# A change to a kernel

A Trainium2 kernel in Tile. Each change is traced through the code before it is run; then its result is given, and at the end why.

## The inputs

From the reference program:

~~~python
D_MODEL = 1024
BATCH = 1
SEQ = 256
DEPTH = 2
HEAD_DIM = 64
NA_HEADS = 8
NA_WIDTH = NA_HEADS * HEAD_DIM
GRID_W = 64
NA_KH_MAX = 8
NA_KW = 16
NA_QCOLS = 16
NA_KCOLS = NA_QCOLS + NA_KW
SW_HEADS = 8
SW_KV_HEADS = 2
SW_GROUP = SW_HEADS // SW_KV_HEADS
SW_WIDTH = SW_HEADS * HEAD_DIM
SW_KV_WIDTH = SW_KV_HEADS * HEAD_DIM
SW_WINDOW = 128
SW_BLOCK = 128
ROT_DIM = HEAD_DIM // 4
ROPE_THETA = 500000.0
OFF_QNA = NA_WIDTH
OFF_KNA = 2 * NA_WIDTH
OFF_VNA = 3 * NA_WIDTH
OFF_QSW = OFF_VNA + SW_WIDTH
OFF_KSW = OFF_QSW + SW_KV_WIDTH
OFF_VSW = OFF_KSW + SW_KV_WIDTH
N_BRANCHES = 2
PROJ_COLS = OFF_VSW + N_BRANCHES * D_MODEL
D_FF_DENSE = 2816
N_EXPERTS = 8
TOP_K = 2
D_FF_EXPERT = 3584
N_DENSE_LAYERS = (DEPTH + 1) // 2
N_MOE_LAYERS = DEPTH // 2
DEEPNORM_ALPHA = (2 * DEPTH) ** 0.25
DEEPNORM_BETA = (8 * DEPTH) ** -0.25
LN_EPS = 1e-5
NEG_INF = -1e30
kernel_name = "hybrid_natten_swa_moe_deepnorm"
~~~

The reference program's inputs, by name, type and shape:

~~~text
x: float32 [1, 256, 1024]
emb_ln_g: float32 [1024]
emb_ln_b: float32 [1024]
w_in: float32 [2, 1024, 4352]
b_gate: float32 [2, 2048]
na_rpb: float32 [2, 8, 15, 31]
sw_sink: float32 [2, 8]
w_branch_na: float32 [2, 512, 1024]
w_branch_sw: float32 [2, 512, 1024]
w_out: float32 [2, 1024, 1024]
ln1_g: float32 [2, 1024]
ln1_b: float32 [2, 1024]
ffn_w_gate: float32 [1, 1024, 2816]
ffn_w_up: float32 [1, 1024, 2816]
ffn_w_down: float32 [1, 2816, 1024]
moe_router: float32 [1, 1024, 8]
moe_w_gate: float32 [1, 8, 1024, 3584]
moe_w_up: float32 [1, 8, 1024, 3584]
moe_w_down: float32 [1, 8, 3584, 1024]
ln2_g: float32 [2, 1024]
ln2_b: float32 [2, 1024]
~~~

## The kernel

This version passes the check below. Parts that the changes do not touch are left out, as marked.

~~~python
import math
from contextlib import ExitStack
import numpy as np
import concourse.bass as bass
import concourse.tile as tile
from concourse import mybir
from concourse.bass import ds
from concourse._compat import with_exitstack
F32 = mybir.dt.float32
F32R = mybir.dt.float32r
BF16 = mybir.dt.bfloat16
I32 = mybir.dt.int32
AF = mybir.ActivationFunctionType
OP = mybir.AluOpType
AX = mybir.AxisListType
S, D, DEPTH = 256, 1024, 2
KC = D // 128
HD = 64
NH = 8
GRID_W, NA_KW = 64, 16
PROJ = 4352
FD, FE, NE = 2816, 3584, 8
ALPHA = (2 * DEPTH) ** 0.25
EPS = 1e-5
NEG = -1e30
RPB_R, RPB_C = 15, 31
TAB = 5 * RPB_C + 64
EARLY, LAST = (1, 5), 4
PE, ACT, DVE = (mybir.EngineType.PE, mybir.EngineType.Activation, mybir.EngineType.DVE)
SA, SB = 64, 32
SLOTS = SA + SB
C_COS, C_SIN, C_SWM, C_NAM, C_TRI, C_IOTA, C_LOW, C_ID, C_END = np.cumsum(
# ... lines 33 to 45 left out
    st = np.clip(qc - NA_KW // 2, 0, GRID_W - NA_KW)
# ... lines 47 to 54 left out
def tile_encoder(ctx: ExitStack, tc: tile.TileContext, x_in, emb_g, emb_b, w_in, b_gate, na_rpb, sw_sink,
# ... lines 56 to 59 left out
    cp = ctx.enter_context(tc.tile_pool(name="consts", bufs=1))
    wp = ctx.enter_context(tc.tile_pool(name="weights", bufs=4))
    xp = ctx.enter_context(tc.tile_pool(name="xres", bufs=1))
    bp = ctx.enter_context(tc.tile_pool(name="branches", bufs=1))
    rp = ctx.enter_context(tc.tile_pool(name="route", bufs=1))
    sp = ctx.enter_context(tc.tile_pool(name="small", bufs=4))
    pp = ctx.enter_context(tc.tile_pool(name="psum", bufs=4, space=bass.MemoryType.PSUM))
    def mm_bank():
        return pp.tile([128, 512], F32, tag="mm", name="mm")
    def acc_bank(i):
        return pp.tile([128, 512], F32, tag=f"a{i}", name=f"a{i}", bufs=1)
    flip = [0]
    part = [0]
    def part_tile(shape, name, step=1, dt=F32):
        k = (part[0] + 1) % 2
        part[0] += step
        return sp.tile(shape, dt, tag=f"part{k}", name=name, bufs=1)
    def tr_bank():
        flip[0] ^= 1
        return acc_bank(2 + flip[0])
    def y_bank():
        flip[0] ^= 1
        return acc_bank(flip[0])
    xt = xp.tile([128, 2, D], F32, name="x")
# ... lines 84 to 86 left out
    pcol = cp.tile([128, 96], F32, name="pcol")
    ident = cp.tile([128, 128], F32, name="ident")
# ... lines 89 to 91 left out
    cst = cp.tile([128, C_ID - C_TRI], F32, name="cst")
# ... lines 93 to 95 left out
    sinks = cp.tile([128, DEPTH, NH], F32, name="sinks")
    def late_loads():
        nc.sync.dma_start(cst, consts_in[:, C_TRI:C_ID])
        nc.sync.dma_start(sinks, sw_sink.rearrange("l h -> (l h)").partition_broadcast(128))
    ones = rp.tile([128, 128], BF16, name="ones")
    pool.memset(ones, 1.0)
    def warm(n):
        ps = mm_bank().rearrange("p (a b) -> p a b", a=4)
        for _ in range(n):
            pe.matmul(ps, ones, ones[:, None, :].to_broadcast([128, 4, 128]), start=True, stop=True)
    eps = cp.tile([128, 1], F32, name="eps")
    dve.memset(eps, EPS)
    hold = []
    def hold_back(n, a, v):
        hold[:] = [n, a.ins, v.ins]
# ... lines 111 to 115 left out
    only_extra = [None]
    def raw_tile(room=None, dt=F32):
        turn[0] += 1
        if room is None and rooms:
            p, tag, bufs = rooms[turn[0] % len(rooms)]
            return p.tile([128, 2048], dt, tag=tag, name="raw", **bufs)
        if room:
            return extra[0].tile([128, 2048], dt, tag="xraw", name="xraw")
        return wp.tile([128, 2048], dt, tag="raw", name="raw")
    def split_tile(name):
        nth[0] += 1
        if nth[0] // 2 % 4 == 3:
            return wp.tile([128, 2048], F32R, tag=name + "4", name=name, bufs=1)
        return wp.tile([128, 2048], F32R, tag=name, name=name, bufs=3)
    def load_w(src, a, b, loads=1, splits=1):
# ... lines 131 to 135 left out
        behind, after = hold and hold[0] <= 0, hold[1:]
# ... lines 137 to 153 left out
        return hi, lo
    def load_raw(src, a, b, loads=1):
        raw = raw_tile(only_extra[0])[:, :a * b].rearrange("p (a b) -> p a b", a=a)
        for i in range(0, a, a // loads):
            nc.sync.dma_start(raw[:, i:i + a // loads], src[:, i:i + a // loads])
        return raw
    def mm3(o, lh, ll, rh, rl, first, last):
        pe.matmul(o, lh, rh, start=first, stop=False)
        pe.matmul(o, lh, rl, start=False, stop=False)
        pe.matmul(o, ll, rh, start=False, stop=last)
    sq = []
    def ln_stats(v):
        st = sp.tile([128, 2, 6], F32, name="bnst")
        mv = sp.tile([128, 2], F32, name="bnmv")
        rs = sp.tile([128, 1], F32, name="bnrs")
        for i in range(2):
            dve.bn_stats(st[:, i], v[:, i * 512:(i + 1) * 512])
        dve.bn_aggr(mv, st)
        sq[:] = [act.activation(rs, mv[:, 1:2], AF.Sqrt, bias=eps)]
        return mv[:, 0:1], rs
    def ln_norm(v, stats):
        mean, rs = stats
        dve.reciprocal(rs, rs)
        return sq[0], dve.tensor_scalar(v, v, mean, rs, op0=OP.subtract, op1=OP.mult)
    def bcast(v, eng=pool):
        g = xp.tile([128, D], F32, tag="gb", name="gb", bufs=1)
        eng.dma_start(g, v.partition_broadcast(128))
        return g
    def ln_apply(x, g, bsrc, eng):
        for t in range(2):
            eng.tensor_mul(x[:, t], x[:, t], g)
        b = bcast(bsrc)
        for t in range(2):
            eng.tensor_add(x[:, t], x[:, t], b)
    def ln_col(ln, c):
        return pcol[:, ln * 16 + c:ln * 16 + c + 1], pcol[:, ln * 16 + 8 + c:ln * 16 + 9 + c]
    def new_xT():
        return (xp.tile([128, KC, S], F32R, tag="xTh", name="xTh"),
                xp.tile([128, KC, S], F32R, tag="xTl", name="xTl"))
    def to_xT(x, ln, t, hi, lo, full=None, mid=None):
        tk = slice(t * 128, (t + 1) * 128)
# ... lines 195 to 220 left out
    def finish(x, accs, t, free):
        for n in range(2):
            sl = x[:, t, n * 512:(n + 1) * 512]
            dve.scalar_tensor_tensor(sl, sl, ALPHA, accs[2 * t + n], op0=OP.mult, op1=OP.add)
        a, v = ln_norm(x[:, t], ln_stats(x[:, t]))
        if t:
            hold_back(free, a, v)
    def mixer(l, xh, xl, rest, x, mp, close_attention, early):
        ap = open_pool("att%d" % l, 1, "right")
        win = w_in[l].rearrange("(c p) n -> p c n", p=128)
        att = ap.tile([128, C_TRI], F32, name="att")
# ... lines 232 to 234 left out
        nam = att[:, C_NAM:C_TRI]
        def load_cols(c0, n):
            return [load_w(win[:, kh * 4:kh * 4 + 4, c0:c0 + n], 4, n) for kh in range(2)]
        def proj_x(ws, n, t, evict, between=None):
            ps = mm_bank()[:, :n]
            tk = slice(t * 128, (t + 1) * 128)
            with ExitStack() as es:
                for c in range(KC):
                    wh, wl = ws[c // 4]
                    if between and c == 2:
                        es.enter_context(tc.manual_schedule(engines={PE}))
                        between()
                    mm3(ps, xh[:, c, tk], xl[:, c, tk], wh[:, c % 4], wl[:, c % 4], c == 0, c == 7)
            return evict(t, ps)
        def proj_w(c0, evict):
            wh, wl = load_w(win[:, :, c0:c0 + 256], 8, 256)
            ps = mm_bank().rearrange("p (m s) -> p m s", m=2)
            for m in range(2):
                for c in range(KC):
                    cs = slice(m * 128, (m + 1) * 128)
                    mm3(ps[:, m], wh[:, c, cs], wl[:, c, cs], xh[:, c], xl[:, c], c == 0, c == 7)
            evict(ps)
        qksw = ap.tile([128, 2, 10, HD], F32, tag="qksw", name="qksw")
        vsw = ap.tile([128, 2, 2, HD], F32, name="vsw")
        vna = ap.tile([128, 2, NH, HD], F32, name="vna")
        qkT = ap.tile([128, 2, 4, S], F32, tag="qkT", name="qkT")
        qsT = ap.tile([128, 4, S], F32, name="qsT")
        ksT = ap.tile([128, 2, S], F32, name="ksT")
        gates = [mp.tile([128, 2, S], F32, tag="gm", name="gate", bufs=8) for _ in range(8)]
        def ev_kv(t, ps):
            act.activation(qksw[:, t, 8:10].rearrange("p h d -> p (h d)"), ps[:, :128], AF.Copy)
            return act.activation(vsw[:, t].rearrange("p h d -> p (h d)"), ps[:, 128:256], AF.Copy)
        def ev_q(t, ps):
            act.activation(qksw[:, t, 0:8].rearrange("p h d -> p (h d)"), ps, AF.Copy, scale=0.125)
        def ev_vna(t, ps):
            return act.activation(vna[:, t].rearrange("p h d -> p (h d)"), ps, AF.Copy)
# ... lines 271 to 295 left out
        rope = ap.tile([128, 3, 2, 10, 8], F32, tag="pt", name="rope", bufs=2)
# ... lines 297 to 303 left out
        kdup = ap.tile([128, 2, 2, 2, HD], F32, tag="pt", name="kdup", bufs=2)
# ... lines 305 to 314 left out
        def backward(v):
            return v.rearrange("p k (b s) -> p (k b) s", s=64)[:, :, ::-1]
        def scores(qT, kT, sc, add, sink):
# ... lines 318 to 324 left out
            nm = sp.tile([128, 4], F32, name="nm")
            sc4 = sc.rearrange("p i t s -> p (i t) s")
            den = sp.tile([128, 4], F32, name="den")
            rec = sp.tile([128, 4], F32, name="rec")
# ... lines 329 to 336 left out
            if sink is not None:
                es = sp.tile([128, 4], F32, name="es")
# ... lines 339 to 344 left out
        def attend(sc, v, yh, yl, rev=False):
            pts = []
            for i in range(2):
# ... lines 348 to 351 left out
                pt = ap.tile([128, 2, S], F32, tag="pt", name="pt", bufs=2)
# ... lines 353 to 357 left out
            def out():
                yb = y_bank()[:, :S]
                for kc in range(2):
                    for i in range(2):
                        pe.matmul(yb[i * 64:(i + 1) * 64], v(kc, i), pts[i][:, kc], start=kc == 0, stop=kc == 1)
                act.activation(yh, yb, AF.Copy)
                dve.tensor_sub(yl, yb, yh)
            return out
        sw = bp.tile([128, 2, 4, S], F32R, tag="br0", name="sw")
        na = bp.tile([128, 2, 4, S], F32R, tag="br1", name="na")
        swh, swl, nah, nal = sw[:, 0], sw[:, 1], na[:, 0], na[:, 1]
        def sw_scores(c):
            sc = ap.tile([128, 2, 2, S], F32, tag="sc", name="sc", bufs=3)
            scores(qsT[:, c], ksT[:, c // 2], sc, swm, sinks[:, l, 2 * c:2 * c + 2, None])
            return lambda: attend(sc, lambda kc, i: vsw[:, kc, c // 2], swh[:, c], swl[:, c])
        def na_table(h):
            tab = xp.tile([128, 4, TAB], F32, tag="gb", name="tab", bufs=1)
            for r in range(2):
                off = ((l * NH + h) * RPB_R + 5 - r) * RPB_C + 15 - 63
                pool.dma_start(tab[r * 64:(r + 1) * 64],
                               bass.AP(tensor=na_rpb.tensor, offset=na_rpb.offset + off,
                                       ap=[[1, 64], [RPB_R * RPB_C, 4], [1, TAB]]))
            return tab
        def na_bias(c, tab):
            if c:
                sc = ap.tile([128, 2, 2, S], F32, tag="sc", name="nb", bufs=3)
            else:
                sc = ap.tile([128, 2, 2, S], F32, tag="qksw", name="nb0")
            for qt in range(2):
                h = 2 * (c % 2)
                v = tab[:, h:h + 2, 62 * (1 - qt):62 * (1 - qt) + 157]
                v = bass.AP(tensor=v.tensor, offset=v.offset, ap=[v.ap[0], v.ap[1], [RPB_C, 4], [1, 64]])
                pool.tensor_add(sc[:, :, qt].rearrange("p i (k c) -> p i k c", k=4), v,
                                nam[:, None, None, :].to_broadcast([128, 2, 4, 64]))
            return sc
        def na_scores(c, sc):
            scores(qkT[:, 0, c], qkT[:, 1, c], sc, None, None)
            return lambda: attend(sc, lambda kc, i: vna[:, kc, 2 * c + i], nah[:, c], nal[:, c], True)
        def ev_qk(c):
            o = qkT[:, c // 2, 2 * (c % 2):2 * (c % 2) + 2]
            if c >= 2:
                return lambda ps: act.activation(o, ps, AF.Copy)
            return lambda ps: act.activation(o.rearrange("p k (b s) -> p (k b) s", s=64), backward(ps), AF.Copy,
                                             scale=0.125)
        def ev_gate(j):
            def ev(ps):
                for m in range(2):
                    b, g = divmod(2 * j + m, 8)
                    act.activation(gates[g][:, b], ps[:, m], AF.Identity,
                                   bias=pcol[:, 64 + l * 16 + 2 * j + m:65 + l * 16 + 2 * j + m])
            return ev
# ... lines 409 to 425 left out
        for n in range(2):
            ws = [load_w(wb[l].rearrange("(c p) n -> p c n", p=128)[:, :, n * 512:(n + 1) * 512], 4, 512)
                  for wb in (w_bna, w_bsw)]
            for mi in range(4):
# ... lines 430 to 439 left out
                mg = mp.tile([128, 2, S], F32R, tag="gm", name="merged", bufs=8)
# ... lines 441 to 446 left out
        def product(t, n, c):
            tk = slice(t * 128, (t + 1) * 128)
            wh, wl = wos[n][c // 4]
            mm3(accs[2 * t + n], merged[c][:, 0, tk], merged[c][:, 1, tk], wh[:, c % 4], wl[:, c % 4], c == 0, c == 7)
# ... lines 451 to 456 left out
        with tc.manual_schedule(engines={PE}):
# ... lines 458 to 466 left out
    def open_pool(name, bufs, side):
        es = ExitStack()
        p = es.enter_context(tc.tile_pool(name=name, bufs=bufs, side=side, reuse_waits="tile"))
        pools[name] = es
        return p
    def dense_ffn(x, xh, xl, rest, fp, early):
        wg = ffn_g[0].rearrange("(c p) n -> p c n", p=128)
        wu = ffn_u[0].rearrange("(c p) n -> p c n", p=128)
        wd = ffn_d[0].rearrange("(c p) n -> p c n", p=128)
        accs = [acc_bank(i) for i in range(4)]
        NJ = FD // 256
        def load_gu(j):
            return [load_w(w[:, :, j * 256:(j + 1) * 256], 8, 256) for w in (wg, wu)]
        def new_h():
            return (fp.tile([128, 2, S], F32R, name="hh", bufs=4), fp.tile([128, 2, S], F32R, name="hl", bufs=4))
        def first():
# ... lines 483 to 486 left out
            for t in range(2):
# ... lines 488 to 496 left out
                h = fp.tile([128, S], F32, name="h", bufs=3)
# ... lines 498 to 510 left out
        def gate_up(j):
            ws = load_gu(j)
            hh, hl = new_h()
            for m in range(2):
                cs = slice(m * 128, (m + 1) * 128)
                ps = mm_bank().rearrange("p (b s) -> p b s", b=2)
                for b, (wh, wl) in enumerate(ws):
                    for c in range(KC):
                        mm3(ps[:, b], wh[:, c, cs], wl[:, c, cs], xh[:, c], xl[:, c], c == 0, c == 7)
                h = fp.tile([128, S], F32, name="h", bufs=3)
                act.activation(h, ps[:, 0], AF.Silu)
                dve.tensor_mul(h, h, ps[:, 1])
                act.activation(hh[:, m], h, AF.Copy)
                dve.tensor_sub(hl[:, m], h, hh[:, m])
            return hh, hl
        def load_d(j):
            return load_w(wd[:, 2 * j:2 * j + 2], 2, 1024)
        def down(j, t, h, d):
            tk = slice(t * 128, (t + 1) * 128)
            (hh, hl), (dh, dl) = h, d
            for n in range(2):
                ns = slice(n * 512, (n + 1) * 512)
                for m in range(2):
                    mm3(accs[2 * t + n], hh[:, m, tk], hl[:, m, tk], dh[:, m, ns], dl[:, m, ns],
                        j == 0 and m == 0, j == NJ - 1 and m == 1)
        steps = first()
        hs = [next(steps)]
# ... lines 538 to 559 left out
    def early(ln):
        nxt[:] = new_xT()
        yield to_xT(xt, ln, 0, *nxt)
    def rest(ln, g, b):
        def part():
            out = to_xT(xt, ln, 1, *xT)
            if ln == 0:
                return lambda: ln_apply(xt, bcast(g, nc.sync), b, pool)
            hold_back(0, *out)
            ln_apply(xt, bcast(g), b, pool)
            return out[0]
        return part
    ln_norm(xt[:, 0], ln_stats(xt[:, 0]))
    nxt[:] = new_xT()
    with tc.manual_schedule(engines={PE, ACT, DVE}):
# ... lines 575 to 579 left out
    with tc.tile_pool(name="mix0", bufs=1) as mp:
        mixer(0, *xT, rest(0, emb_g, emb_b), xt, mp, lambda ap: pools["att0"].close(), early(1))
    xT = list(nxt)
    with tc.tile_pool(name="ffn0", bufs=1) as fp:
# ... lines 584 to 586 left out
    def prefetch_room(ap):
        pools["att1"].close()
        extra.append(open_pool("wextra", 7, "right"))
        ctx.push(pools["wextra"])
        rt["wr"] = wr = xp.tile([128, KC, 32], F32, tag="gb", name="wr", bufs=1)
        pool.memset(wr, 0.0)
        pool.dma_start(wr[:, :, 0:NE], router[0].rearrange("(c p) e -> p c e", p=128))
    trib = rp.tile([128, 128], BF16, name="trib")
    pool.tensor_copy(trib, tri)
    lg = rp.tile([128, 2, NE], F32, name="lg")
    rank = rp.tile([128, 2, NE], F32, name="rank")
    Ab = rp.tile([128, 2, NE], BF16, name="Ab")
    A = rp.tile([128, 2, NE], F32, name="A")
    pos = rp.tile([128, 2, NE], F32, name="pos")
    cnt_f = rp.tile([128, NE], F32, name="cnt_f")
    def route(t):
        tk = slice(t * 128, (t + 1) * 128)
        if not t:
            rt["xth"] = bp.tile([128, 2, D], F32R, tag="br0", name="xth")
            rt["xtl"] = bp.tile([128, 2, D], F32R, tag="br1", name="xtl")
            rt["xfull"] = xp.tile([128, KC, S], F32, tag="xTh", name="xfull")
# ... lines 608 to 613 left out
        ps = mm_bank()
# ... lines 615 to 620 left out
        ps = mm_bank()[:, :128]
# ... lines 622 to 625 left out
        this = lg[:, t, :, None].to_broadcast([128, NE, NE])
        other = lg[:, t, None, :].to_broadcast([128, NE, NE])
        dve.tensor_tensor(eq, other, this, op=OP.is_equal)
        dve.tensor_tensor(gt, other, this, op=OP.is_gt)
# ... lines 630 to 635 left out
        ps = mm_bank()
# ... lines 637 to 647 left out
    with tc.tile_pool(name="mix1", bufs=1, reuse_waits="tile") as mp:
        mixer(1, *xT, rest(2, ln2_g[0], ln2_b[0]), xt, mp, prefetch_room, routed)
    ep = ctx.enter_context(tc.tile_pool(name="moe", bufs=1, reuse_waits="tile"))
    xth, xtl = rt["xth"], rt["xtl"]
    def route_weights():
        oh = [ep.tile([128, 2, NE], F32, name=f"oh{i}") for i in range(2)]
        v = [ep.tile([128, 2], F32, name=f"v{i}") for i in range(2)]
        tmp = ep.tile([128, 2, NE], F32, name="rt_tmp")
        for i in range(2):
            dve.tensor_scalar(oh[i], rank, float(i), None, op0=OP.is_equal)
            dve.tensor_mul(tmp, oh[i], lg)
            dve.reduce_sum(v[i], tmp, axis=AX.X)
        w1 = ep.tile([128, 2], F32, name="w1")
        e2 = v[1]
        dve.tensor_sub(e2, v[1], v[0])
        act.activation(e2, e2, AF.Exp)
        dve.tensor_scalar(w1, e2, 1.0, None, op0=OP.add)
        dve.reciprocal(w1, w1)
        dve.tensor_mul(e2, e2, w1)
        comb = ep.tile([128, 2, NE], F32, name="comb")
        dve.tensor_mul(comb, oh[0], w1[:, :, None].to_broadcast([128, 2, NE]))
        dve.tensor_mul(tmp, oh[1], e2[:, :, None].to_broadcast([128, 2, NE]))
        dve.tensor_add(comb, comb, tmp)
        return comb
    FIXED = 2
    RANK_AT = [3, 0, 4, 1, 2, 5]
    WIDE = [True] * FIXED + [r < 3 for r in RANK_AT]
    def take_turns(comb):
        n, own = NE - FIXED, slice(FIXED, NE)
        who = ep.tile([128, n], I32, name="who")
        cap, left = (ep.tile([128, NE], F32, name=v) for v in ("cap", "left"))
        cmax = ep.tile([128, 1], F32, name="cmax")
        cmi = ep.tile([128, 1], I32, name="cmi")
        c = cnt_f[:, own]
        this, other = c[:, :, None].to_broadcast([128, n, n]), c[:, None, :].to_broadcast([128, n, n])
        g, q = (ep.tile([128, n, n], F32, name="turn%d" % i) for i in range(2))
        dve.tensor_tensor(q, other, this, op=OP.is_equal)
        dve.tensor_tensor(g, other, this, op=OP.is_gt)
        dve.tensor_tensor(q, q, low[:, own, own], op=OP.mult)
        dve.tensor_add(g, g, q)
        rk = ep.tile([128, n], F32, name="turn_rk")
        dve.tensor_reduce(rk, g, axis=AX.X, op=OP.add)
        for i, r in enumerate(RANK_AT):
            dve.tensor_scalar(g[:, i], rk, float(r), None, op0=OP.is_equal)
        res = []
        for k, v in enumerate((pos, comb)):
            o = ep.tile([128, 2, NE], F32, name="turn_v%d" % k)
            dve.tensor_copy(o[:, :, 0:FIXED], v[:, :, 0:FIXED])
            for t in range(2):
                dve.tensor_mul(q, g, v[:, t, None, own].to_broadcast([128, n, n]))
                dve.tensor_reduce(o[:, t, own], q, axis=AX.X, op=OP.add)
            res.append(o)
        dve.tensor_mul(q, g, iota[:, None, FIXED - 1:NE - 1].to_broadcast([128, n, n]))
        at = ep.tile([128, n], F32, name="turn_at")
        dve.tensor_reduce(at, q, axis=AX.X, op=OP.add)
        dve.tensor_copy(who, at)
        dve.memset(cap, float(SLOTS))
        dve.tensor_scalar(cap[:, own], rk, sum(WIDE) - FIXED - 0.5, float(SB), op0=OP.is_lt, op1=OP.mult)
        dve.tensor_scalar(cap[:, own], cap[:, own], float(SA), None, op0=OP.add)
        dve.tensor_sub(left, cnt_f, cap)
        dve.reduce_max(cmax, left, axis=AX.X)
        dve.tensor_scalar(cmi, cmax, float(SLOTS), None, op0=OP.add)
        return res[0], res[1], who, cap, cmi
    def gather(S_sel, n, bank=lambda c2: mm_bank()):
        gx = xp.tile([128, KC, 256], F32, tag="xTh", name="gx")[:, :, :n]
        pss = {}
        def token_tile(c2, t):
            if not t:
                pss[c2] = bank(c2).rearrange("p (c s) -> p c s", c=2)[:, :, :n]
            for i in range(2):
                c = 2 * c2 + i
                for k, src in enumerate((xth, xtl)):
                    pe.matmul(pss[c2][:, i], src[:, t, c * 128:(c + 1) * 128], S_sel[:, t], start=i + k + t == 0,
                              stop=i + k + t == 3)
        def out(c2):
            g, b = ln_col(3, 2 * c2)
            act.activation(gx[:, 2 * c2], pss[c2][:, 0], AF.Identity, bias=b, scale=g)
            g, b = ln_col(3, 2 * c2 + 1)
            dve.tensor_scalar(gx[:, 2 * c2 + 1], pss[c2][:, 1], g, b, op0=OP.mult, op1=OP.add)
        def step(c2):
            for t in range(2):
                token_tile(c2, t)
            out(c2)
        return gx, [lambda c2=c2: step(c2) for c2 in range(KC // 2)], (token_tile, out)
    def select(S_sel, sl, pcols, ts=(0, 1)):
        for t in ts:
            dve.tensor_scalar(S_sel[:, t, sl], iota, pcols(t), None, op0=OP.is_equal)
    SLICES = [(0, 1024), (1024, 1024), (2048, 1024), (3072, 512)]
    LASTJ = len(SLICES) - 1
    pack = {}
    def new_pack():
        pk = xp.tile([128, 2, 256], F32, tag="gb", name="pack", bufs=1)
        pool.tensor_copy(pk[:, 1, 0:128].rearrange("p (a s) -> p a s", a=2),
                         iota[:, None, 0:SA].to_broadcast([128, 2, SA]))
        pool.tensor_copy(pk[:, 1, 128:256].rearrange("p (a s) -> p a s", a=4),
                         iota[:, None, SA:SLOTS].to_broadcast([128, 4, SB]))
        pack["hbT"], pack["rows"] = pk[:, 0], pk[:, 1]
    def expert_start(pcols, wide=True):
        S2 = part_tile([128, 2, 256], "S2", dt=F32R)
        na = 1 + wide
        for t in range(2):
            dve.tensor_scalar(S2[:, t, 0:128 * na], pack["rows"][:, 0:128 * na], pcols(t), None, op0=OP.is_equal)
        ps = mm_bank().rearrange("p (a s) -> p a s", a=2)
        for a in range(na):
            for t in range(2):
                pe.transpose(ps[:, a, t * 128:(t + 1) * 128], S2[:, t, a * 128:(a + 1) * 128].bitcast(F32), ident)
        ST = ep.tile([128, 2, S], F32R, name="ST")
        dve.tensor_copy(ST[:, 0:na], ps[:, 0:na])
        return ST
    def gate_up(wg, wu, gx, j, between=None, wide=True):
        c0, W = SLICES[j]
        nk, H = 2048 // W, W // 2
        A, B = [], mm_bank() if wide else None
        for b, w in enumerate((wg, wu)):
            A.append(mm_bank())
            if wide:
                outB = B[:, b * 256:b * 256 + W // 4].rearrange("p (m f) -> p m f", f=128)
            for kk in range(KC // nk):
                wt = load_raw(w[:, kk * nk:(kk + 1) * nk, c0:c0 + W], nk, W)
                wq = wt.rearrange("p k (h m s f) -> p k h s m f", h=2, s=2, f=128)
                for k in range(nk):
                    c = kk * nk + k
                    first, last = c == 0, c == KC - 1
                    for i in range(4):
                        pe.matmul(A[b][i * 32:i * 32 + 32, 0:H], gx[:, c, i % 2 * 32:i % 2 * 32 + 32],
                                  wt[:, k, i // 2 * H:i // 2 * H + H], start=first, stop=last)
                    for i in range(4 if wide else 0):
                        pe.matmul(outB[i * 32:i * 32 + 32], gx[:, c, SA:SLOTS], wq[:, k, i // 2, i % 2],
                                  start=first, stop=last)
            if b == 0 and between:
                between()
        ha = part_tile([128, 512], "eh")[:, 0:H]
        act.activation(ha, A[0][:, 0:H], AF.Silu)
        dve.tensor_mul(ha, ha, A[1][:, 0:H])
        if not wide:
            return ha,
        hb = ep.tile([128, 256], F32, name="hb")[:, 0:W // 4]
        act.activation(hb, B[:, 0:W // 4], AF.Silu)
        dve.tensor_mul(hb, hb, B[:, 256:256 + W // 4])
        return ha, hb
    def h_turn(h, tiles=None):
        if tiles is None:
            tiles = ep.tile([128, 512], F32, name="haT"), pack["hbT"]
        out = []
        for i, v in enumerate(h):
            n = v.shape[1]
            ps = mm_bank()[:, 0:n]
            for m in range(n // 128):
                pe.transpose(ps[:, m * 128:(m + 1) * 128], v[:, m * 128:(m + 1) * 128], ident)
            hT = tiles[i][:, 0:n]
            if i:
                dve.tensor_copy(hT, ps)
            else:
                act.activation(hT, ps, AF.Copy)
            out.append(hT)
        return out
    def downA(hT, yA, m, wt, ns, first, last):
        for i in range(4):
            pe.matmul(yA[i * 32:i * 32 + 32], hT[0][:, m * 128 + i * 32:m * 128 + i * 32 + 32], wt[i // 2][:, ns],
                      start=first, stop=last)
    def downB(hT, yB, m, wt, ns, first, last):
        for i in range(4):
            pe.matmul(yB[i * 32:i * 32 + 32], hT[1][:, m * 128 + i * 32:m * 128 + i * 32 + 32], wt[i][:, ns],
                      start=first, stop=last)
    def down(wd, hT, yb, j, between=()):
        between = list(between)
        c0, W = SLICES[j]
        k0, nh = c0 // 128, W // 256
        tiles = []
        NS = [slice(0, 512), slice(512, 1024)]
        for m in range(nh):
            wt = load_raw(wd[:, k0 + m:k0 + m + nh + 1:nh], 2, 1024)
            tiles.append([wt[:, i] for i in range(2)])
            for n in range(2):
                downA(hT, yb[n], m, tiles[m], NS[n], j == 0 and m == 0, j == LASTJ and m == nh - 1)
            if m % 2:
                quarters = [tiles[m - 1][0], tiles[m][0], tiles[m - 1][1], tiles[m][1]]
                for n in range(len(yb) - 2):
                    downB(hT, yb[2 + n], m // 2, quarters, NS[n], j == 0 and m == 1, j == LASTJ and m == nh - 1)
            if between:
                between.pop(0)()
    def expert_out(yb, n, ys):
        y = raw_tile(only_extra[0], F32R).rearrange("p (a f) -> p a f", a=4)
        for a in range(len(yb) // 2):
            act.activation(y[:, 2 * a], yb[2 * a + n], AF.Copy)
            dve.tensor_sub(y[:, 2 * a + 1], yb[2 * a + n], y[:, 2 * a])
        ys.append(y[:, 0:len(yb)])
    def scatter(ST, ys, ccols, t, n):
        ns = slice(n * 512, (n + 1) * 512)
        tk = slice(t * 128, (t + 1) * 128)
        ps = mm_bank()
        k = ys[n].shape[1]
        for i in range(k):
            pe.matmul(ps, ST[:, i // 2, tk], ys[n][:, i], start=i == 0, stop=i == k - 1)
        dve.scalar_tensor_tensor(xt[:, t, ns], ps, ccols(t), xt[:, t, ns], op0=OP.mult, op1=OP.add)
    def expert_end(ST, ys, ccols):
        for n in range(2):
            for t in range(2):
                scatter(ST, ys, ccols, t, n)
    st = rp.tile([128, 2, 2, 6], F32, name="out_st")
    mv = rp.tile([128, 2, 2], F32, name="out_mv")
    sd = rp.tile([128, 2], F32, name="out_sd")
    nm = rp.tile([128, 1], F32, name="out_nm")
    def out_part(n):
        for t in range(2):
            dve.bn_stats(st[:, t, n], xt[:, t, n * 512:(n + 1) * 512])
    def out_stats():
        for t in range(2):
            dve.bn_aggr(mv[:, t], st[:, t])
        act.activation(sd, mv[:, :, 1], AF.Sqrt, bias=eps)
        dve.reciprocal(sd, sd)
        dve.scalar_tensor_tensor(nm, mv[:, 1, 0:1], -1.0, sd[:, 1:2], op0=OP.mult, op1=OP.mult)
    def last_down(wd, hT, yb, ST, ccols):
        k0 = SLICES[LASTJ][0] // 128
        ys = []
        for n in range(2):
            dw = load_raw(wd[:, k0:k0 + 4, n * 512:(n + 1) * 512], 4, 512, 1 + n)
            w = [dw[:, i] for i in range(4)]
            for m in range(2):
                downA(hT, yb[n], m, (w[m], w[2 + m]), slice(None), False, m == 1)
                if n and m == 0:
                    for t in range(2):
                        scatter(ST, ys, ccols, t, 0)
            if len(yb) > 2:
                downB(hT, yb[2 + n], 0, w, slice(None), False, True)
            expert_out(yb, n, ys)
        out_part(0)
        for t in range(2):
            scatter(ST, ys, ccols, t, 1)
            dve.bn_stats(st[:, t, 1], xt[:, t, 512:])
    mgv = moe_g[0].rearrange("e (c p) n -> p e c n", p=128)
    muv = moe_u[0].rearrange("e (c p) n -> p e c n", p=128)
    mdv = moe_d[0].rearrange("e (c p) n -> p e c n", p=128)
    turns = []
    def pair_select(Sp, pi, ts=(0, 1)):
        for i in range(2):
            e = 2 * pi + i
            src = turns[0] if turns else pos
            select(Sp, slice(i * 128, (i + 1) * 128), lambda t: src[:, t, e:e + 1], ts)
    def pair_start(pi):
        Sp = ep.tile([128, 2, 256], F32R, name="Sp")
        pair_select(Sp, pi)
        gx, steps, _ = gather(Sp, 256)
        return Sp, gx, steps
# ... lines 892 to 894 left out
    Sp = ep.tile([128, 2, 256], F32R, name="Sp")
    gx, _, (gather_tile, gather_out) = gather(Sp, 256, acc_bank)
    with tc.manual_schedule(engines={PE}):
        steps = route(1)
# ... lines 899 to 914 left out
    pair = Sp, gx, None
# ... lines 916 to 919 left out
    late = None
    ends = []
    for e in range(NE):
        Sp, gx, _ = pair
        hs = slice(e % 2 * 128, e % 2 * 128 + 128)
        wide = WIDE[e]
        if e < FIXED:
            wg, wu, wd = (w[:, e] for w in (mgv, muv, mdv))
        else:
            it = nc.values_load(turns[2][0:1, e - FIXED:e - FIXED + 1], engines=[mybir.EngineType.SP], min_val=0, max_val=NE - 1,
                                skip_runtime_bounds_check_because="a sum with one term, the index of an expert")
            wg, wu, wd = (w[:, ds(it, 1)].rearrange("p e c n -> p (e c) n") for w in (mgv, muv, mdv))
        for j in range(LASTJ + 1):
            final = e == NE - 1 and j == LASTJ
            held = []
            def turn_late(held=held, late=late, final=final):
                if late:
                    held.append(late[0]())
            with ExitStack() as es:
                if e == j == 0:
                    es.enter_context(tc.manual_schedule(engines={PE}))
                h = gate_up(wg, wu, gx[:, :, hs], j, turn_late, wide)
# ... lines 942 to 950 left out
            if final:
                last_t = ep.tile([128, 512], F32, tag="Sp", name="hT")
                pair = []
                steps = [lambda: None, lambda: pair.append(h_turn(h, (last_t[:, 0:256], last_t[:, 256:384])))]
            if late:
                late[1](held[0], steps)
            if j == 1:
                ST = expert_start(lambda t: turns[0][:, t, e:e + 1], wide)
            if j == 0:
                yb = [acc_bank(n) for n in range(4 if wide else 2)]
            def late_down(hT, between, e=e, j=j, wd=wd, ST=ST if j else None, yb=yb, final=final):
                ccols = lambda t: turns[1][:, t, e:e + 1]
                if final:
                    return last_down(wd, pair[0], yb, ST, ccols)
                down(wd, hT, yb, j, between)
                if j == LASTJ:
                    ys = []
                    for n in range(2):
                        expert_out(yb, n, ys)
                    ends.append(lambda: expert_end(ST, ys, ccols))
            late = (lambda h=h: h_turn(h)), late_down
    with tc.manual_schedule(engines={PE}):
        late[1](None, [])
    out_stats()
# ... lines 975 to 978 left out
    _, _, _, cap, cmi = turns
    cnt = nc.values_load(cmi[0:1, 0:1], min_val=0, max_val=S)
    with tc.If(cnt > SLOTS):
        only_extra[0] = True
# ... lines 983 to 985 left out
        with tc.For_i(0, -(-(S - SA) // SLOTS), 1):
            dve.tensor_scalar(pos, pos, -float(SLOTS), None, op0=OP.add)
            with tc.For_i(0, NE, 1) as e:
                pe_col = ep.tile([128, 2, 1], F32, name="pe_col")
                ce_col = ep.tile([128, 2, 1], F32, name="ce_col")
                dve.tensor_copy(pe_col, pos[:, :, ds(e, 1)])
                dve.tensor_copy(ce_col, comb[:, :, ds(e, 1)])
                Sp = ep.tile([128, 2, 256], F32R, name="Sp")
# ... lines 994 to 997 left out
                wg, wu, wd = (w[:, ds(e, 1)].rearrange("p e c n -> p (e c) n") for w in (mgv, muv, mdv))
                ST = expert_start(lambda t: pe_col[:, t])
                yb = [acc_bank(n) for n in range(4)]
                for j in range(LASTJ + 1):
                    hT = h_turn(gate_up(wg, wu, gx, j))
                    down(wd, hT, yb, j)
                ys = []
                for n in range(2):
                    expert_out(yb, n, ys)
                expert_end(ST, ys, lambda t: ce_col[:, t])
        for n in range(2):
            out_part(n)
        out_stats()
    ov = out[0].rearrange("(t p) d -> p t d", p=128)
    with tc.manual_schedule(engines={ACT, DVE}):
# ... lines 1013 to 1024 left out
_INS = ["x", "emb_ln_g", "emb_ln_b", "w_in", "b_gate", "na_rpb", "sw_sink", "w_branch_na", "w_branch_sw", "w_out",
        "ln1_g", "ln1_b", "ffn_w_gate", "ffn_w_up", "ffn_w_down", "moe_router", "moe_w_gate", "moe_w_up",
        "moe_w_down", "ln2_g", "ln2_b"]
_OUTS = [((1, S, D), "float32")]
def kernel(**inputs):
# ... lines 1030 to 1042 left out
    for name in _INS + ["pcol", "consts"]:
        a = laid[name] if name in laid else _np.ascontiguousarray(inputs[name])
        arrays[f"in_{name}_dram"] = a
        args.append(nc.dram_tensor(f"in_{name}_dram", a.shape, _mybir.dt.from_np(a.dtype), kind="ExternalInput").ap())
    for i, (shape, dtype) in enumerate(_OUTS):
        dt = _mybir.dt.from_np(_np.dtype(dtype))
        args.append(nc.dram_tensor(f"out_{i}_dram", shape, dt, kind="ExternalOutput").ap())
# ... lines 1050 to 1054 left out
~~~

## The check

Each version is built for the chip and then run in the instruction-level simulator with its race detector on. The run must end, and the outputs must be finite and agree with the reference within bounds. A version can fail by a data race, a semaphore race, a deadlock, NaN or inf, wrong values, a read of memory that it has not written, or a refusal by the build. The simulator fills memory that was never written with NaN and refuses most reads of bytes that still belong to an earlier tile. Tile gives a tile its slot at its first write; tiles of one tag take their slots in the order in which the code first writes them, while other ready work may be reordered; a deadlock over slots is found when the kernel is built. The race detector takes semaphore waits and drains, with what follows from them, as order. Queue order serves between TensorE's matmuls and transposes, except in the row-tile case below; on another engine it does not order a compute instruction's write after an earlier compute instruction's read, whatever the distance. It also counts as data races, when nothing orders them, two engines on one PSUM bank and 32-partition quadrant, reads included; two matmuls from different row tiles of one tiling mode into one bank and quadrant; and two Pool instructions in which different Q7 cores both read or both write the same 16 partitions, the cores being counted from each operand's start partition. A wait on an engine's compute instruction covers its earlier compute instructions. Most reads of SBUF or PSUM bytes last written under another tensor's name are refused, padding included.

## Change 1, to the kernel above

~~~diff
--- before.py
+++ after.py
@@ -26,7 +26,7 @@
 RPB_R, RPB_C = 15, 31
 TAB = 5 * RPB_C + 64
 EARLY, LAST = (1, 5), 4
-PE, ACT, DVE = (mybir.EngineType.PE, mybir.EngineType.Activation, mybir.EngineType.DVE)
+PE, ACT, DVE, SP = (mybir.EngineType.PE, mybir.EngineType.Activation, mybir.EngineType.DVE, mybir.EngineType.SP)
 SA, SB = 64, 32
 SLOTS = SA + SB
 C_COS, C_SIN, C_SWM, C_NAM, C_TRI, C_IOTA, C_LOW, C_ID, C_END = np.cumsum(
@@ -736,148 +736,120 @@
     LASTJ = len(SLICES) - 1
     pack = {}
     def new_pack():
-        pk = xp.tile([128, 2, 256], F32, tag="gb", name="pack", bufs=1)
-        pool.tensor_copy(pk[:, 1, 0:128].rearrange("p (a s) -> p a s", a=2),
+        pk = xp.tile([128, 256], F32, tag="gb", name="pack", bufs=1)
+        pool.tensor_copy(pk[:, 0:128].rearrange("p (a s) -> p a s", a=2),
                          iota[:, None, 0:SA].to_broadcast([128, 2, SA]))
-        pool.tensor_copy(pk[:, 1, 128:256].rearrange("p (a s) -> p a s", a=4),
+        pool.tensor_copy(pk[:, 128:256].rearrange("p (a s) -> p a s", a=4),
                          iota[:, None, SA:SLOTS].to_broadcast([128, 4, SB]))
-        pack["hbT"], pack["rows"] = pk[:, 0], pk[:, 1]
+        pack["rows"] = pk
     def expert_start(pcols, wide=True):
-        S2 = part_tile([128, 2, 256], "S2", dt=F32R)
+        S2 = part_tile([128, 2, 256], "S2")
         na = 1 + wide
         for t in range(2):
             dve.tensor_scalar(S2[:, t, 0:128 * na], pack["rows"][:, 0:128 * na], pcols(t), None, op0=OP.is_equal)
-        ps = mm_bank().rearrange("p (a s) -> p a s", a=2)
+        ps = tr_bank().rearrange("p (a s) -> p a s", a=2)
         for a in range(na):
             for t in range(2):
-                pe.transpose(ps[:, a, t * 128:(t + 1) * 128], S2[:, t, a * 128:(a + 1) * 128].bitcast(F32), ident)
-        ST = ep.tile([128, 2, S], F32R, name="ST")
+                pe.transpose(ps[:, a, t * 128:(t + 1) * 128], S2[:, t, a * 128:(a + 1) * 128], ident)
+        ST = ep.tile([128, 2, S], F32, name="ST")
         dve.tensor_copy(ST[:, 0:na], ps[:, 0:na])
         return ST
-    def gate_up(wg, wu, gx, j, between=None, wide=True):
+    def gate_up(wg, wu, gx, j, wide=True):
         c0, W = SLICES[j]
-        nk, H = 2048 // W, W // 2
+        nk, Q = 2048 // W, W // 4
         A, B = [], mm_bank() if wide else None
         for b, w in enumerate((wg, wu)):
             A.append(mm_bank())
-            if wide:
-                outB = B[:, b * 256:b * 256 + W // 4].rearrange("p (m f) -> p m f", f=128)
+            sets = [A[b][:, 0:Q], A[b][:, Q:2 * Q]] + ([B[:, b * 256:b * 256 + Q]] if wide else [])
             for kk in range(KC // nk):
                 wt = load_raw(w[:, kk * nk:(kk + 1) * nk, c0:c0 + W], nk, W)
-                wq = wt.rearrange("p k (h m s f) -> p k h s m f", h=2, s=2, f=128)
                 for k in range(nk):
                     c = kk * nk + k
-                    first, last = c == 0, c == KC - 1
-                    for i in range(4):
-                        pe.matmul(A[b][i * 32:i * 32 + 32, 0:H], gx[:, c, i % 2 * 32:i % 2 * 32 + 32],
-                                  wt[:, k, i // 2 * H:i // 2 * H + H], start=first, stop=last)
-                    for i in range(4 if wide else 0):
-                        pe.matmul(outB[i * 32:i * 32 + 32], gx[:, c, SA:SLOTS], wq[:, k, i // 2, i % 2],
-                                  start=first, stop=last)
-            if b == 0 and between:
-                between()
-        ha = part_tile([128, 512], "eh")[:, 0:H]
-        act.activation(ha, A[0][:, 0:H], AF.Silu)
-        dve.tensor_mul(ha, ha, A[1][:, 0:H])
-        if not wide:
-            return ha,
-        hb = ep.tile([128, 256], F32, name="hb")[:, 0:W // 4]
-        act.activation(hb, B[:, 0:W // 4], AF.Silu)
-        dve.tensor_mul(hb, hb, B[:, 256:256 + W // 4])
-        return ha, hb
-    def h_turn(h, tiles=None):
-        if tiles is None:
-            tiles = ep.tile([128, 512], F32, name="haT"), pack["hbT"]
+                    for s, out in enumerate(sets):
+                        for q in range(4):
+                            pe.matmul(out[q * 32:q * 32 + 32], gx[:, c, s * 32:s * 32 + 32],
+                                      wt[:, k, q * Q:(q + 1) * Q], start=c == 0 and s != 1, stop=c == KC - 1 and s != 0)
+        n = 3 if wide else 2
+        h = part_tile([128, 512], "eh")[:, 0:2 * Q]
+        act.activation(h, A[0][:, 0:2 * Q], AF.Silu)
+        dve.tensor_mul(h, h, A[1][:, 0:2 * Q])
+        parts = [(h, 2)]
+        if wide:
+            hb = ep.tile([128, 256], F32, name="hb")[:, 0:Q]
+            act.activation(hb, B[:, 0:Q], AF.Silu)
+            dve.tensor_mul(hb, hb, B[:, 256:256 + Q])
+            parts.append((hb, 1))
+        return parts
+    def h_turn(parts):
+        hT = ep.tile([128, 768], F32, name="hT", bufs=2)
         out = []
-        for i, v in enumerate(h):
-            n = v.shape[1]
-            ps = mm_bank()[:, 0:n]
-            for m in range(n // 128):
-                pe.transpose(ps[:, m * 128:(m + 1) * 128], v[:, m * 128:(m + 1) * 128], ident)
-            hT = tiles[i][:, 0:n]
-            if i:
-                dve.tensor_copy(hT, ps)
-            else:
-                act.activation(hT, ps, AF.Copy)
-            out.append(hT)
+        at = 0
+        for v, n in parts:
+            N = v.shape[1]
+            nb = N // n // 32
+            dve.transpose(hT[:, at:at + N], v.rearrange("p (s f b) -> p s b f", s=n, f=32))
+            out += [hT[:, at + i * 32 * nb:at + (i + 1) * 32 * nb].rearrange("p (b s) -> p b s", b=nb)
+                    for i in range(n)]
+            at += N
         return out
-    def downA(hT, yA, m, wt, ns, first, last):
-        for i in range(4):
-            pe.matmul(yA[i * 32:i * 32 + 32], hT[0][:, m * 128 + i * 32:m * 128 + i * 32 + 32], wt[i // 2][:, ns],
-                      start=first, stop=last)
-    def downB(hT, yB, m, wt, ns, first, last):
-        for i in range(4):
-            pe.matmul(yB[i * 32:i * 32 + 32], hT[1][:, m * 128 + i * 32:m * 128 + i * 32 + 32], wt[i][:, ns],
-                      start=first, stop=last)
-    def down(wd, hT, yb, j, between=()):
+    def down(wd, hT, yb, j, between=(), final=False):
         between = list(between)
         c0, W = SLICES[j]
-        k0, nh = c0 // 128, W // 256
-        tiles = []
-        NS = [slice(0, 512), slice(512, 1024)]
-        for m in range(nh):
-            wt = load_raw(wd[:, k0 + m:k0 + m + nh + 1:nh], 2, 1024)
-            tiles.append([wt[:, i] for i in range(2)])
+        nb = W // 128
+        for m in range(nb):
+            if m % 2 == 0:
+                wt = load_raw(wd[:, c0:c0 + W].rearrange("e (p b) n -> p (e b) n", b=nb)[:, m:m + 2], 2, 1024,
+                              1 + (final and m + 2 == nb))
+            w = wt[:, m % 2]
+            first, last = j == m == 0, j == LASTJ and m == nb - 1
             for n in range(2):
-                downA(hT, yb[n], m, tiles[m], NS[n], j == 0 and m == 0, j == LASTJ and m == nh - 1)
-            if m % 2:
-                quarters = [tiles[m - 1][0], tiles[m][0], tiles[m - 1][1], tiles[m][1]]
-                for n in range(len(yb) - 2):
-                    downB(hT, yb[2 + n], m // 2, quarters, NS[n], j == 0 and m == 1, j == LASTJ and m == nh - 1)
-            if between:
+                for s in range(2):
+                    r = n * 64 + s * 32
+                    pe.matmul(yb[0][r:r + 32], hT[s][:, m], w[:, n * 512:(n + 1) * 512], start=first, stop=last)
+            if len(yb) > 1:
+                for q in range(4):
+                    pe.matmul(yb[1][q * 32:q * 32 + 32, 0:256], hT[2][:, m], w[:, q * 256:(q + 1) * 256],
+                              start=first, stop=last)
+            if between and m % 2:
                 between.pop(0)()
-    def expert_out(yb, n, ys):
-        y = raw_tile(only_extra[0], F32R).rearrange("p (a f) -> p a f", a=4)
-        for a in range(len(yb) // 2):
-            act.activation(y[:, 2 * a], yb[2 * a + n], AF.Copy)
-            dve.tensor_sub(y[:, 2 * a + 1], yb[2 * a + n], y[:, 2 * a])
-        ys.append(y[:, 0:len(yb)])
-    def scatter(ST, ys, ccols, t, n):
-        ns = slice(n * 512, (n + 1) * 512)
+    def expert_out(yb):
+        y = ep.tile([128, 768], F32, name="y")
+        act.activation(y[:, 0:512], yb[0], AF.Copy)
+        if len(yb) > 1:
+            dve.tensor_copy(y[:, 512:768], yb[1][:, 0:256])
+        return y[:, 0:512 + 256 * (len(yb) - 1)]
+    def scatter(ST, y, ccols, t):
         tk = slice(t * 128, (t + 1) * 128)
-        ps = mm_bank()
-        k = ys[n].shape[1]
-        for i in range(k):
-            pe.matmul(ps, ST[:, i // 2, tk], ys[n][:, i], start=i == 0, stop=i == k - 1)
-        dve.scalar_tensor_tensor(xt[:, t, ns], ps, ccols(t), xt[:, t, ns], op0=OP.mult, op1=OP.add)
-    def expert_end(ST, ys, ccols):
+        wide = y.shape[1] > 512
+        pss = [tr_bank() for _ in range(2)]
         for n in range(2):
-            for t in range(2):
-                scatter(ST, ys, ccols, t, n)
+            r = slice(n * 64, n * 64 + 64)
+            pe.matmul(pss[n], ST[r, 0, tk], y[r, 0:512], start=True, stop=not wide)
+        for q in range(4 if wide else 0):
+            r = slice(q * 32, q * 32 + 32)
+            pe.matmul(pss[q // 2][:, q % 2 * 256:q % 2 * 256 + 256], ST[r, 1, tk], y[r, 512:768], start=False,
+                      stop=q % 2 == 1)
+        for n in range(2):
+            ns = slice(n * 512, (n + 1) * 512)
+            dve.scalar_tensor_tensor(xt[:, t, ns], pss[n], ccols(t), xt[:, t, ns], op0=OP.mult, op1=OP.add)
+    def expert_end(ST, y, ccols):
+        for t in range(2):
+            scatter(ST, y, ccols, t)
     st = rp.tile([128, 2, 2, 6], F32, name="out_st")
     mv = rp.tile([128, 2, 2], F32, name="out_mv")
     sd = rp.tile([128, 2], F32, name="out_sd")
     nm = rp.tile([128, 1], F32, name="out_nm")
-    def out_part(n):
-        for t in range(2):
+    def out_part(t):
+        for n in range(2):
             dve.bn_stats(st[:, t, n], xt[:, t, n * 512:(n + 1) * 512])
-    def out_stats():
-        for t in range(2):
-            dve.bn_aggr(mv[:, t], st[:, t])
-        act.activation(sd, mv[:, :, 1], AF.Sqrt, bias=eps)
-        dve.reciprocal(sd, sd)
-        dve.scalar_tensor_tensor(nm, mv[:, 1, 0:1], -1.0, sd[:, 1:2], op0=OP.mult, op1=OP.mult)
-    def last_down(wd, hT, yb, ST, ccols):
-        k0 = SLICES[LASTJ][0] // 128
-        ys = []
-        for n in range(2):
-            dw = load_raw(wd[:, k0:k0 + 4, n * 512:(n + 1) * 512], 4, 512, 1 + n)
-            w = [dw[:, i] for i in range(4)]
-            for m in range(2):
-                downA(hT, yb[n], m, (w[m], w[2 + m]), slice(None), False, m == 1)
-                if n and m == 0:
-                    for t in range(2):
-                        scatter(ST, ys, ccols, t, 0)
-            if len(yb) > 2:
-                downB(hT, yb[2 + n], 0, w, slice(None), False, True)
-            expert_out(yb, n, ys)
-        out_part(0)
-        for t in range(2):
-            scatter(ST, ys, ccols, t, 1)
-            dve.bn_stats(st[:, t, 1], xt[:, t, 512:])
+    def out_stats(t):
+        dve.bn_aggr(mv[:, t], st[:, t])
+        act.activation(sd[:, t:t + 1], mv[:, t, 1:2], AF.Sqrt, bias=eps)
+        dve.reciprocal(sd[:, t:t + 1], sd[:, t:t + 1])
+        if t:
+            dve.scalar_tensor_tensor(nm, mv[:, 1, 0:1], -1.0, sd[:, 1:2], op0=OP.mult, op1=OP.mult)
     mgv = moe_g[0].rearrange("e (c p) n -> p e c n", p=128)
     muv = moe_u[0].rearrange("e (c p) n -> p e c n", p=128)
-    mdv = moe_d[0].rearrange("e (c p) n -> p e c n", p=128)
     turns = []
     def pair_select(Sp, pi, ts=(0, 1)):
         for i in range(2):
@@ -924,21 +896,19 @@
         hs = slice(e % 2 * 128, e % 2 * 128 + 128)
         wide = WIDE[e]
         if e < FIXED:
-            wg, wu, wd = (w[:, e] for w in (mgv, muv, mdv))
+            wg, wu, wd = mgv[:, e], muv[:, e], moe_d[0, e:e + 1]
         else:
-            it = nc.values_load(turns[2][0:1, e - FIXED:e - FIXED + 1], engines=[mybir.EngineType.SP], min_val=0, max_val=NE - 1,
+            it = nc.values_load(turns[2][0:1, e - FIXED:e - FIXED + 1], engines=[SP], min_val=0, max_val=NE - 1,
                                 skip_runtime_bounds_check_because="a sum with one term, the index of an expert")
-            wg, wu, wd = (w[:, ds(it, 1)].rearrange("p e c n -> p (e c) n") for w in (mgv, muv, mdv))
+            wg, wu = (w[:, ds(it, 1)].rearrange("p e c n -> p (e c) n") for w in (mgv, muv))
+            wd = moe_d[0, ds(it, 1)]
         for j in range(LASTJ + 1):
             final = e == NE - 1 and j == LASTJ
-            held = []
-            def turn_late(held=held, late=late, final=final):
-                if late:
-                    held.append(late[0]())
             with ExitStack() as es:
                 if e == j == 0:
                     es.enter_context(tc.manual_schedule(engines={PE}))
-                h = gate_up(wg, wu, gx[:, :, hs], j, turn_late, wide)
+                h = gate_up(wg, wu, gx[:, :, hs], j, wide)
+            hT = h_turn(h)
             if e == 0 and j == 1:
                 comb = route_weights()
                 turns += take_turns(comb)
@@ -949,29 +919,26 @@
             if j == 1 and ends:
                 ends.pop()()
             if final:
-                last_t = ep.tile([128, 512], F32, tag="Sp", name="hT")
-                pair = []
-                steps = [lambda: None, lambda: pair.append(h_turn(h, (last_t[:, 0:256], last_t[:, 256:384])))]
+                act.activation(sd[:, 0:1], eps, AF.Sqrt)
             if late:
-                late[1](held[0], steps)
+                late(steps)
             if j == 1:
                 ST = expert_start(lambda t: turns[0][:, t, e:e + 1], wide)
             if j == 0:
-                yb = [acc_bank(n) for n in range(4 if wide else 2)]
-            def late_down(hT, between, e=e, j=j, wd=wd, ST=ST if j else None, yb=yb, final=final):
+                yb = [acc_bank(n) for n in range(1 + wide)]
+            def late(between, e=e, j=j, hT=hT, wd=wd, ST=ST if j else None, yb=yb, final=final):
                 ccols = lambda t: turns[1][:, t, e:e + 1]
-                if final:
-                    return last_down(wd, pair[0], yb, ST, ccols)
-                down(wd, hT, yb, j, between)
+                down(wd, hT, yb, j, between, final)
                 if j == LASTJ:
-                    ys = []
-                    for n in range(2):
-                        expert_out(yb, n, ys)
-                    ends.append(lambda: expert_end(ST, ys, ccols))
-            late = (lambda h=h: h_turn(h)), late_down
+                    y = expert_out(yb)
+                    if not final:
+                        return ends.append(lambda: expert_end(ST, y, ccols))
+                    for t in range(2):
+                        scatter(ST, y, ccols, t)
+                        out_part(t)
+                        out_stats(t)
     with tc.manual_schedule(engines={PE}):
-        late[1](None, [])
-    out_stats()
+        late(())
     gbf = raw_tile(False)
     gf, bf = gbf[:, :D], gbf[:, D:]
     pool.dma_start(gf, ln2_g[1].partition_broadcast(128))
@@ -995,19 +962,16 @@
                 gx, steps, _ = gather(Sp[:, :, 0:128], 128)
                 for step in steps:
                     step()
-                wg, wu, wd = (w[:, ds(e, 1)].rearrange("p e c n -> p (e c) n") for w in (mgv, muv, mdv))
+                wg, wu = (w[:, ds(e, 1)].rearrange("p e c n -> p (e c) n") for w in (mgv, muv))
+                wd = moe_d[0, ds(e, 1)]
                 ST = expert_start(lambda t: pe_col[:, t])
-                yb = [acc_bank(n) for n in range(4)]
+                yb = [acc_bank(n) for n in range(2)]
                 for j in range(LASTJ + 1):
-                    hT = h_turn(gate_up(wg, wu, gx, j))
-                    down(wd, hT, yb, j)
-                ys = []
-                for n in range(2):
-                    expert_out(yb, n, ys)
-                expert_end(ST, ys, lambda t: ce_col[:, t])
-        for n in range(2):
-            out_part(n)
-        out_stats()
+                    down(wd, h_turn(gate_up(wg, wu, gx, j)), yb, j)
+                expert_end(ST, expert_out(yb), lambda t: ce_col[:, t])
+        for t in range(2):
+            out_part(t)
+            out_stats(t)
     ov = out[0].rearrange("(t p) d -> p t d", p=128)
     with tc.manual_schedule(engines={ACT, DVE}):
         for t, n in ((1, 1), (0, 0), (0, 1), (1, 0)):
~~~

### Trace

**Step 1. The hunks.**
- Constants: adds the name `SP`.
- `new_pack`: `pk` becomes [128, 256], tag `gb`; `pack["hbT"]` goes.
- `expert_start`: `S2` and `ST` become F32; the PSUM tile moves from `mm` to `tr_bank()` (`a2`/`a3`).
- `gate_up`: new `sets` layout in banks `A[0]`, `A[1]`, `B`; new start flags; `between` removed.
- `h_turn`: `dve.transpose` into `hT` [128, 768], bufs=2, in place of PE transposes.
- `down`: new weight view; outputs in `yb[0]` (`a0`) and `yb[1]` (`a1`).
- `expert_out`: one tile `y` [128, 768].
- `scatter`: matmuls over 64 and 32 partitions into two `tr_bank()` tiles.
- `out_part`, `out_stats`: per token tile; `last_down` and `mdv` removed.
- Main loop: `wd` from `moe_d`, `hT = h_turn(h)` at once, a `Sqrt` into `sd[:, 0:1]`, new `late`.
- Overflow loop: the same helpers, `yb` of two banks.

**Step 2. `gate_up`: do the start flags clear an open sum?**
For j=0, W=1024, nk=2, Q=256; for j=3, W=512, nk=4, Q=128.
At c=0, s=0 has start set and writes `A[b][q*32:q*32+32, 0:256]`. The Trainium skill, PSUM page, states that such a matmul clears the bits of the whole bank on the quadrants written. Then s=1 has `start=c == 0 and s != 1` false, finds columns 256:512 clear and overwrites. For c=1 to 7 both column sets accumulate.
In `B`, b=0 runs c=0 to 7 in columns 0:Q. Then b=1 starts at column 256 and clears bits only, after the first sum is complete; the data stay for `act.activation(hb, B[:, 0:Q], AF.Silu)`.
All operands span 128 partitions, so only column tiles are involved. A wide call takes three `mm` tiles of four. The flags hold.

**Step 3. `h_turn` and `down`: do the features line up?**
`h[q*32+r, s*Q+col]` holds slot s*32+r, feature q*Q+col.
For j=0, part `(h, 2)`: N=512, nb=8. The view `"p (s f b) -> p s b f"` gives col = f*8+b. A 32×32 block transpose leaves in `hT[s][q*32+f, b, r]` the feature q*256+f*8+b = (q*32+f)*8+b.
The weight view `"e (p b) n -> p (e b) n"` with b=8 puts row p*8+b on partition p. These agree.
For j=3: N=256, nb=4, feature q*128+f*4+b = p*4+b, and `nb = W // 128` = 4. `hb` gives N=Q and the same nb, at offset 512 (j=0) or 256 (j=3), ending at 768 or 384.
Input and output of the transpose are SBUF and start at partition 0. The Trainium skill does not say whether the builder accepts a strided four-dimensional input here, so a refusal remains possible.
Rows of `yb[0]`: r = 0, 32, 64, 96 for (n, s) = (0,0), (0,1), (1,0), (1,1). Each quadrant has its own start at j=m=0. `yb[1]` quadrant q holds slots 64 to 95 for output columns q*256 onward. Each quadrant carries one group from j=0 to j=3.

**Step 4. Slots: does any tag wait on itself?**
`hT`, bufs=2: trip j writes `hT(j)`, then `late(steps)` reads `hT(j-1)`. `hT(j+1)` takes the slot of `hT(j-1)`, whose readers were traced in trip j. No cycle.
`a0`: expert e+1 first writes it in `late` at its j=1; `expert_out` of expert e read the old tile in `late` at j=0 of e+1.
`y`, one slot: written at (e+1, j=0), read by `ends.pop()()` at (e+1, j=1), next written at (e+2, j=0).
`ST`, one slot: `ends.pop()()` stands before `expert_start` in the j=1 trip, so the old readers come first.
`tr_bank`: two consecutive calls flip, so `pss` is one `a2` and one `a3`. Both are read by `scalar_tensor_tensor` before the next pair is asked for. Lines 899 to 914, where `gather` uses `acc_bank`, are left out.

**Step 5. Who writes what is read?**
`expert_out` reads all 512 columns of `yb[0]` and columns 0:256 of `yb[1]`, all written in Step 3, by ACT and DVE on different banks. For a narrow expert `y[:, 0:512]` and `ST[:, 0]` are the only parts read, and both are written. `sd[:, 0:1]` is written from `eps` and rewritten in `out_stats(0)`. `nm` reads `mv[:, 1]` only when t=1, after `bn_aggr`. No unwritten read appears.

**Step 6. `scatter`, values.**
`ST[:, 0]` row a selects slot a mod 64, so rows 64 to 127 repeat slots 0 to 63, matching `y` rows for n=1. `ST[:, 1]` row a selects slot 64 + a mod 32, matching quadrant q of `y[:, 512:768]`. Column block q goes to `pss[q // 2]` at offset q%2*256, which is output column q*256. The first matmul sets the bits on all 512 columns, so the `start=False` matmuls add. The arithmetic is right.

**Step 7. `scatter`, row tiles: do two of them share a bank?**
The old scatter contracted over 128 partitions. The new one, for wide expert 0, t=0, with `pss` = banks P0, P1:
- n=0: rows 0:64 into P0, all 128 partitions, columns 0:512.
- n=1: rows 64:128 into P1.
- q=0: rows 0:32 into P0, columns 0:256.
- q=1: rows 32:64 into P0, columns 256:512.
- q=2: rows 64:96 into P1, columns 0:256.
- q=3: rows 96:128 into P1, columns 256:512.

The Trainium skill, TensorE page, ties the row tile to the start partition of the operands. The two 64-row matmuls are different row tiles but write different banks, so that pair is clear.
q=0 and q=1 have the same tiling mode, 32 rows by 128 columns, with row tiles 0 and 32. Each output covers `ST[r, 1, tk]`'s 128 columns, so all four quadrants of P0. The Trainium skill, PSUM page, states that different row tiles may not access one bank together, and that disjoint columns do not help.
Is anything between them? They are consecutive TensorE instructions with the same inputs `ST` and `y`, already waited for by n=0. Tile gives two TensorE instructions on one PSUM tile queue order only, and the check does not accept queue order across row tiles. No other engine touches `pss` until the `scalar_tensor_tensor` lines. q=2 and q=3 repeat the pattern in P1.
`WIDE[0]` is True through `[True] * FIXED`, so this is reached at e=1, j=1 by `ends.pop()()`. The pair is an unordered same-bank access.

**Step 8. The rest.**
`RANK_AT[-1]` = 5 makes expert 7 narrow, so the final scatter has only the two 64-row matmuls in separate banks. The overflow loop is wide and would meet Step 7 again, later. SBUF: `hT` takes 6144 bytes and `y` 3072, against the removed 2048 of `haT`; the total cannot be formed from the printed lines.

**Step 9. Weighing.**
The layouts, flags, slots and first writes close. A build refusal, over the strided transpose input or 7 KiB of growth in the `moe` pool, would come earlier but is only possible. The row-tile pair of Step 7 occurs on every schedule, in the first scatter of expert 0. The version is expected to build and then stop on a data race between the q=0 and q=1 matmuls in one PSUM bank.

Verdict before the run: it fails with a data race (chance of passing: 7 in 100).

### Result

The version failed with a data race.

~~~text
PsumBankConflict: PSUM bank conflict (core 0): PE WRITE(a2_7324) and the earlier PE WRITE(a2_7324) both use PSUM bank 5, partitions 0-31, and nothing orders them: the earlier instruction is PE instruction #5203 and engine PE is only synchronized with PE instructions through #5008. PSUM collision: two Tensor Engine matmuls from different row tiles (stationary operands at SBUF partitions 0 and 32, tiling mode 32x128) write the same PSUM bank quadrant (partitions 0-127 and 0-127) without ordering. The PE array runs different row tiles of one tiling mode concurrently; on trn2 this is NRT error 1004 (PSUM_COLLISION) at 4 or more fp32 columns per matmul and silently wrong sums at 1-2 columns.
Prior Instruction I-7328 :  PE Matmult wait:S[DVE_49]>=533 out=[dt.float32@a2_7324_set:[[512, 128], [1, 256]]] in=[dt.float32@y_7099_set+512:[[768, 32], [1, 256]], dt.float32@ST_6265_set+256:[[512, 32], [1, 128]]] start_tensor_calc=False stop_tensor_calc=False tile_size=(32, 128) tile_position=(0, 0) 
Current Instruction I-7329 :  PE Matmult out=[dt.float32@a2_7324_set+256:[[512, 128], [1, 256]]] in=[dt.float32@y_7099_set+25088:[[768, 32], [1, 256]], dt.float32@ST_6265_set+16640:[[512, 32], [1, 128]]] start_tensor_calc=False stop_tensor_calc=True tile_size=(32, 128) tile_position=(32, 0)  update:S[PE_49]+=4
~~~

## Trying a fix

Step 7 found this: I-7328 and I-7329 are q=0 and q=1, row tiles 0 and 32 of mode 32x128, both in `a2_7324`, bank 5. A repair must give the odd quarters banks of their own; ordering alone would need another engine between them.

~~~diff
--- before.py
+++ after.py
@@ -823,4 +823,5 @@
         wide = y.shape[1] > 512
         pss = [tr_bank() for _ in range(2)]
+        odd = [mm_bank()[:, 0:256] for _ in range(2 if wide else 0)]
         for n in range(2):
             r = slice(n * 64, n * 64 + 64)
@@ -828,9 +829,12 @@
         for q in range(4 if wide else 0):
             r = slice(q * 32, q * 32 + 32)
-            pe.matmul(pss[q // 2][:, q % 2 * 256:q % 2 * 256 + 256], ST[r, 1, tk], y[r, 512:768], start=False,
-                      stop=q % 2 == 1)
+            o = odd[q // 2] if q % 2 else pss[q // 2][:, 0:256]
+            pe.matmul(o, ST[r, 1, tk], y[r, 512:768], start=q % 2 == 1, stop=True)
         for n in range(2):
             ns = slice(n * 512, (n + 1) * 512)
             dve.scalar_tensor_tensor(xt[:, t, ns], pss[n], ccols(t), xt[:, t, ns], op0=OP.mult, op1=OP.add)
+            if wide:
+                hs = slice(n * 512 + 256, (n + 1) * 512)
+                dve.scalar_tensor_tensor(xt[:, t, hs], odd[n], ccols(t), xt[:, t, hs], op0=OP.mult, op1=OP.add)
     def expert_end(ST, y, ccols):
         for t in range(2):
~~~

Row tiles 0, 32, 64 and 96 now write four different banks; the 64-row matmuls share a bank only with the 32-row tile of the same start. Two of the four `mm` slots are taken per token tile, and their readers follow at once, so no slot cycle appears. SBUF is unchanged. The odd columns are added in a second sum over the same elements. Code after the first scatter has not run yet, so a hidden fault is the main risk. Chance of passing: 80 in 100.

The patched version passed the check.

The run confirms that the patched version builds and ends without a race and with values in bounds; it was not run on a chip. The patch cures the fault, and by the code in the overflow loop too, which uses the same `scatter`; whether the run entered that loop is not shown. It takes two of the four `mm` slots and adds two DVE sums per wide token tile. "ordering alone would need another engine between them" is too strong: the check also takes drains as order, and a wait of the Tensor engine on the semaphore of its own earlier matmul. "A repair must give the odd quarters banks of their own" is therefore too strong as well: separate banks are one repair, not the only one.

## Why change 1 failed

The rule is in the Trainium skill, PSUM page: different row tiles must not write one bank at the same time, and software has to order them. The old scatter contracted over all 128 partitions, which is a single row tile, so queue order was enough. At 256 fp32 columns per matmul a chip would raise PSUM_COLLISION, status 1004, by that page; this was not run on a chip.

The trace in hindsight. Step 7 decided it. One clause of it is false: it calls the inputs of q=0 and q=1 "already waited for by n=0". The n=0 matmul reads only `y[r, 0:512]`, while `y[:, 512:768]` comes from `dve.tensor_copy`, and the message shows q=0 with its own wait, `S[DVE_49]>=533`. That wait stands before q=0, not between q=0 and q=1, so the conclusion holds. The runs settle both open doubts: the build accepted the strided `dve.transpose` input and the space. Step 4 rested partly on left-out lines around `gather` and `acc_bank`, and said so; the patched version passed with them.

To carry over. When a matmul's contraction is cut to 32 or 64 partitions, list for each PSUM tile the start partitions of the operands of the matmuls that write it. Two different starts in one tiling mode collide in a bank and quadrant even at disjoint columns, unless something beyond queue order separates them.
